# A change to a kernel

A Trainium2 kernel in raw Bass. Each change is traced through the code before it is run; then its result is given, and at the end why.

## The inputs

From the reference program:

~~~python
D_MODEL = 1024
BATCH = 1
SEQ = 512
DEPTH = 2
ROPE_THETA = 10000.0
NORM_EPS = 1e-6
BRANCH_W = D_MODEL // 2
N_BRANCH = 3
GLA_HEADS = 4
GLA_DV = BRANCH_W // GLA_HEADS
GLA_DK = GLA_DV // 2
GLA_RANK = 16
GLA_TAU = 16.0
GLA_CHUNK = 64
GLA_QK_W = GLA_HEADS * GLA_DK
DIFF_HEADS = 4
DIFF_D = BRANCH_W // (2 * DIFF_HEADS)
DIFF_QK_W = DIFF_HEADS * 2 * DIFF_D
DIFF_QBLOCK = 128
DIL_HEADS = 8
DIL_HD = BRANCH_W // DIL_HEADS
DIL_W = DIL_HEADS * DIL_HD
DIL_PATTERNS = ((128, 1), (512, 4), (2048, 16))
DIL_QBLOCK = 64
IN_SPLITS = (
    GLA_QK_W, GLA_QK_W, BRANCH_W, BRANCH_W, GLA_RANK, GLA_RANK,
    DIFF_QK_W, DIFF_QK_W, BRANCH_W, BRANCH_W,
    DIL_W, DIL_W, BRANCH_W, BRANCH_W,
    N_BRANCH * D_MODEL,
)
IN_COLS = sum(IN_SPLITS)
kernel_name = "hybrid_gla_diff_dilated_encoder"
_drawn_inputs = setup_inputs
def setup_inputs(seed: int = 0) -> dict:
    key = jax.random.key(seed)
    ks = jax.random.split(key, 12)
    nrm = jax.random.normal
    return {
        "x": nrm(ks[0], (BATCH, SEQ, D_MODEL), jnp.float32),
        "norm_g": 1.0 + 0.02 * nrm(ks[1], (DEPTH, D_MODEL), jnp.float32),
        "w_in": nrm(ks[2], (DEPTH, D_MODEL, IN_COLS), jnp.float32) * D_MODEL ** -0.5,
        "gla_gate_up": nrm(ks[3], (DEPTH, 2, GLA_RANK, GLA_QK_W), jnp.float32) * GLA_RANK ** -0.5,
        "gla_gate_b": 0.02 * nrm(ks[4], (DEPTH, 2, GLA_QK_W), jnp.float32),
        "gla_norm_g": 1.0 + 0.02 * nrm(ks[5], (DEPTH, GLA_DV), jnp.float32),
        "diff_lambda": 0.1 * nrm(ks[6], (DEPTH, 4, DIFF_D), jnp.float32),
        "diff_norm_g": 1.0 + 0.02 * nrm(ks[7], (DEPTH, 2 * DIFF_D), jnp.float32),
        "w_branch": nrm(ks[8], (DEPTH, N_BRANCH, BRANCH_W, D_MODEL), jnp.float32) * BRANCH_W ** -0.5,
        "w_out": nrm(ks[9], (DEPTH, D_MODEL, D_MODEL), jnp.float32) * D_MODEL ** -0.5,
        "final_norm_g": 1.0 + 0.02 * nrm(ks[10], (D_MODEL,), jnp.float32),
    }
def setup_inputs(seed=0):
    import zlib
    import numpy as np
    out = dict(_drawn_inputs(seed))
    spreads = {}
    factors = {'gla_gate_b': 8.0, 'gla_norm_g': 6.054, 'diff_norm_g': 8.0, 'final_norm_g': 2.918}
    for name, (base, spread) in spreads.items():
        noise = np.random.default_rng([zlib.crc32(name.encode()), seed]).standard_normal(out[name].shape)
        drawn = base * np.exp(spread * noise) if base else spread * noise
        out[name] = __import__('jax').numpy.asarray(drawn.astype(out[name].dtype))
    for name, factor in factors.items():
        out[name] = (out[name] * factor).astype(out[name].dtype)
    return out
~~~

## The kernel

This version passes the check below. Parts that the changes do not touch are left out, as marked.

~~~python
import math
from contextlib import ExitStack
import numpy as np
import concourse.bass as bass
from concourse import mybir
F32 = mybir.dt.float32
F32R = mybir.dt.float32r
U32 = mybir.dt.uint32
ACT = mybir.ActivationFunctionType
ALU = mybir.AluOpType
AX_X = mybir.AxisListType.X
P = 128
DEPTH, S, D = 2, 512, 1024
KT = D // P
QB = S // P
NG = 4
DK, DV = 64, 128
RANK = 16
CH = 64
NC = S // CH
HD = 64
THETA, EPS = 10000.0, 1e-6
PATTERNS = ((128, 1), (512, 4), (2048, 16))
TAU = 16.0
TILES = ["v0", "v1", "v2", "v3", "a", "bq", "bk", "cq", "ck", "ag", "bg", "cg", "m0", "m1", "m2", "m3", "m4", "m5"]
NT = len(TILES)
T = {name: n for n, name in enumerate(TILES)}
UNIT_TILES = TILES[4:]
GU = 3 + len(UNIT_TILES)
ROWS_LAYER = 1 + NG * GU + 12 + 8
BRANCH_ROW, OUT_ROW = 1 + NG * GU, 1 + NG * GU + 12
RAW = 3
LOADS_FIRST = [len([n for n in range(4) if (n + 1) % RAW == s]) for s in range(RAW)]
LOADS_GROUP = [len(range(s, GU, RAW)) for s in range(RAW)]
LOADS_LAYER = [LOADS_FIRST[s] + NG * LOADS_GROUP[s] + len([c for c in range(3, 20) if (c + 2) % RAW == s]) for s in range(RAW)]
assert sum(LOADS_LAYER) == ROWS_LAYER
SLOT = [1, 2, 0, 3, 0, 1, 2, 3, 0, 1, 2, 3, 0, 1, 2, 0, 3]
VALUES = ["bv", "cv", "av"]
assert len(SLOT) == GU and (GU - 3) % RAW == 2
SPLIT = 4
OUT_SLOT = [3, 1, 2, 0]
BRANCH_SLOTS = 3
LAYER_TILES = 1 + NG * NT + 24 + 8
BRANCH_TILE, OUT_TILE = 1 + NG * NT, 1 + NG * NT + 24
FILLERS = ["cg", "m0", "m1", "m2", "m3", "m4", "m5"]
BY_DVE = ["ag", "bg", "cg"]
BY_ACT = [n for n in TILES if n not in BY_DVE]
C_GA, C_GD, C_DL, C_LI, NPAR = 0, 1, 2, 258, 260
class Signal:
    def __init__(self, sem, per, credit=0):
        self.sem, self.per, self.credit = sem, per, credit
    def at(self, n, k):
        return self.sem, n * self.per + (self.credit + k)
class Chain:
    def __init__(self, eng, steps, n):
        self.eng, self.steps, self.n, self.k = eng, steps, n, 0
    def did(self, ins):
        ins.then_inc(self.steps.sem, 1)
        self.k += 1
        return self.k
    def need(self, k):
        self.eng.wait_ge(*self.steps.at(self.n, k))
    def last(self):
        self.need(self.k)
    def close(self):
        assert self.k == self.steps.per, (self.k, self.steps.per)
def arrival(n):
    if n < 4:
        return (n + 1) % RAW, 0, n // RAW + 1
    if n < 4 + GU:
        s = (n - 4) % RAW
        return s, LOADS_GROUP[s], LOADS_FIRST[s] + (n - 4) // RAW + 1
    c = n - BRANCH_ROW
    s = (c + 2) % RAW
    return s, 0, LOADS_FIRST[s] + NG * LOADS_GROUP[s] + c // RAW
def sq_slot(e):
    return 0 if e == 0 else 1 + (e - 1) % 5
def freed_by(u):
    return 4 if u < 3 else T[UNIT_TILES[u - 3]] + 1
def q_of(n, head):
    return 6 * n + head
def high_of(n, head):
    return 6 * n + 2 + head
def low_of(n, head):
    return 6 * n + 4 + head
def unit_of(j):
    return j // 2 if j < 8 else j - 4
def build(nc, x_d, w_d, par_d, up_d, gain_d, cos_d, sin_d, lmask_d, cmask_d, gmask_d, ident_d, out_d, gate_d, xkeep_d):
    with ExitStack() as ctx:
        def sb(name, shape, dt=F32):
            return ctx.enter_context(nc.sbuf_tensor(name, shape, dt))
        def bank(name):
            return ctx.enter_context(nc.psum_tensor(name, [P, S], F32))
        def sig(name, per, credit=0):
            return Signal(ctx.enter_context(nc.semaphore(name)), per, credit)
# ... lines 96 to 100 left out
        hh = sb("hh", [P, KT, S], F32R)
        hl = sb("hl", [P, KT, S], F32R)
        y = sb("y", [P, 3 * NG, S])
        raw_w = sb("raw_w", [P, RAW, 8, P])
        wh = sb("wh", [P, SPLIT, 8, P], F32R)
        wl = sb("wl", [P, SPLIT, 8, P], F32R)
# ... lines 107 to 109 left out
        with nc.sbuf_tensor("group", [P, 3 * NG, S], F32) as group:
# ... lines 111 to 119 left out
        rx, attsum = rr[:, 0, :], rr[:, 1, :]
# ... lines 121 to 129 left out
        six = sb("six", [P, 6, S])
# ... lines 131 to 144 left out
        mean = sb("mean", [P, P], F32R)
        cst = sb("cst", [P, 2])
        gain = sb("gain", [P, (DEPTH + 1) * KT])
        rcol = sb("rcol", [P, QB])
        proj = [bank("proj0"), bank("proj1")]
        score = [bank("score0"), bank("score1")]
        turn = [bank("turn0"), bank("turn1")]
        obank, mbank = bank("obank"), bank("mbank")
# ... lines 153 to 161 left out
        tile_done = sig("tile_done", LAYER_TILES, LAYER_TILES)
        xsum_done = sig("xsum_done", 1)
# ... lines 164 to 173 left out
        xsq_done = sig("xsq_done", KT)
        xr_done = sig("xr_done", 1)
        rx_ready = sig("rx_ready", 1)
        act_pre = sig("act_pre", 1)
        xg_done = sig("xg_done", 3)
# ... lines 179 to 200 left out
        xacc_done = sig("xacc_done", KT - 2, 2 - KT)
# ... lines 202 to 210 left out
        w_ready = sig("w_ready", 12)
        y_read = sig("y_read", 3, 1)
        sq_low_done = sig("sq_low_done", 2)
        s_mean = sig("s_mean", 0)
        dve_grp = sig("dve_grp", 35)
        ab_normed = sig("ab_normed", 1)
        yl_ready = sig("yl_ready", 3 * NG)
        z_read = sig("z_read", 24, 6)
        mixed = sig("mixed", 8, 2)
        dve_mix = sig("dve_mix", 24)
        x_ready = sig("x_ready", 8, 8)
        out_ready = sig("out_ready", 5)
        split_done = sig("split_done", ROWS_LAYER, RAW)
        yh_ab = sig("yh_ab", 2 * NG)
        c_rotated = sig("c_rotated", 1)
        c_parts = sig("c_parts", 1)
        pool_grp = sig("pool_grp", 3)
        out_pool = sig("out_pool", 3)
        pool_high = sig("pool_high", ROWS_LAYER)
        swapped = sig("swapped", 2 * 64)
        gstored = [sig(f"gstored{s}", 3 * 16, 16) for s in range(2)]
        x_kept = sig("x_kept", 16)
        x_back = sig("x_back", 16)
        gloaded = [sig(f"gloaded{s}", 4 * 16) for s in range(2)]
        s_out = sig("s_out", 16)
        block = ctx.enter_context(nc.Block())
        def free_of(name, L, i):
            if name in BY_DVE:
                return dve_free.at(L, len(BY_DVE) * i + (BY_DVE.index(name) + 1))
            return act_free.at(L, len(BY_ACT) * i + (BY_ACT.index(name) + 1))
        def high_of_y(L, k):
            return yh_ab.at(L, k + 1) if k < 2 * NG else yh_c.at(L, k - 2 * NG + 1)
        tbanks = score + [obank]
        def uh(k):
            return yh[:, k, :]
        def ul(k):
            return yh[:, KT + k, :] if k < 4 else yl[:, (3, 4, 5, 9)[k - 4], :]
        def gain_of(n, k):
            return gain[:, n * KT + k:n * KT + k + 1]
        def rows_of(head):
            return slice(HD * head, HD * head + HD)
        def low_parts(eng, t, n, head):
            own, other = rows_of(head), rows_of(1 - head)
            return eng.tensor_tensor(yh[other, q_of(n, head):low_of(n, head) + 1:4, :], t[own, 0:2, :],
                                     yh[own, q_of(n, head):high_of(n, head) + 1:2, :].bitcast(F32), ALU.subtract)
        def apart(eng):
            eng.sem_inc(s_passed.sem, 1)
        @block.sync
        def _(sp):
            for n in range(4):
                t = slice(2 * n, 2 * n + 2)
                sp.dma_start(x[:, t, :], x_d[:, t, :]).then_inc(s_x[n].sem, 16)
            def unit(L, row, slot):
                sp.dma_start(raw_w[:, slot, :, :], w_d[L * ROWS_LAYER + row, :, :].rearrange(
                    "p (t c) -> p t c", c=P)).then_inc(loaded[slot].sem, 16)
            for L in range(DEPTH):
                sp.wait_ge(*y_read.at(L * NG, 0))
                sp.dma_start(par[:, :], par_d[L, :, :]).then_inc(s_par.sem, 16)
                for n in range(RAW if L == 0 else 0, RAW + 1):
                    sp.wait_ge(*split_done.at(L, n + 1 - RAW))
                    unit(L, n, arrival(n)[0])
                if L:
                    sp.wait_ge(*x_ready.at(L, 0))
                    sp.dma_start(xkeep_d, x[:, :, :]).then_inc(x_kept.sem, 16)
                with sp.Fori(0, NG) as i:
                    sp.wait_ge(*soft_ready.at(L * NG + i, 0))
                    sp.dma_start(up[:, :], up_d[L * NG + i, :, :]).then_inc(s_up.sem, 16)
                    for j in range(GU):
                        last = 4 + j - RAW if j >= RAW else 4 + max(n for n in range(GU) if n % RAW == j) - GU
                        sp.wait_ge(*split_done.at(L, i * GU + (last + 1)))
                        unit(L, i * GU + (4 + j), arrival(4 + j)[0])
                for row in range(BRANCH_ROW + RAW, ROWS_LAYER):
                    sp.wait_ge(*split_done.at(L, row - RAW + 1))
                    unit(L, row, arrival(row)[0])
                    if row == BRANCH_ROW + 8:
                        sp.wait_ge(*tile_done.at(L, BRANCH_TILE + 1))
                        if L:
                            sp.wait_ge(*x_kept.at(0, 16))
                        sp.dma_start(x[:, :, :], xkeep_d if L else x_d).then_inc(x_back.sem, 16)
            for k in (3, 0, 4, 5, 1, 6, 7, 2):
                if k >= 3:
                    sp.wait_ge(*out_ready.at(0, k - 2))
                else:
                    sp.wait_ge(*out_pool.at(0, k + 1))
                sp.dma_start(out_d[:, k, :], y[:, k, :]).then_inc(s_out.sem, 16)
            sp.wait_ge(*s_out.at(0, 16 * KT))
        @block.gpsimd
        def _(pool):
            pool.sem_inc(split_done.sem, RAW)
            def split_high(L, i, n, slot, free):
                s, per_group, count = arrival(n)
                src = raw_w[:, s, :, :]
                pool.wait_ge(*loaded[s].at(L, 16 * (i * per_group + count)))
                pool.wait_ge(*tile_done.at(L, free))
                apart(pool)
                pool.tensor_scalar(wh[:, slot, :, :], src, 1.0, 1.0, ALU.mult, ALU.mult).then_inc(pool_high.sem, 1)
            def split_low(L, i, n, slot):
                src = raw_w[:, arrival(n)[0], :, :]
                pool.wait_ge(*pool_high.at(L, i * GU + (n + 1)))
                apart(pool)
                for k in range(0, KT, KT // 2):
                    half = slice(k, k + KT // 2)
                    ins = pool.tensor_tensor(wl[:, slot, half, :], src[:, half, :], wh[:, slot, half, :].bitcast(F32), ALU.subtract)
                ins.then_inc(split_done.sem, 1)
            def split(L, i, n, slot, free):
                split_high(L, i, n, slot, free)
                split_low(L, i, n, slot)
            for L in range(DEPTH):
                pool.wait_ge(*loaded[arrival(0)[0]].at(L, 16 * arrival(0)[2]))
                pool.wait_ge(*tile_done.at(L, OUT_TILE + 5 - LAYER_TILES))
                apart(pool)
                pool.tensor_scalar(wh[:, OUT_SLOT[0], :, :], raw_w[:, arrival(0)[0], :, :], 1.0, 1.0, ALU.mult, ALU.mult).then_inc(pool_high.sem, 1)
                pool.wait_ge(*pool_high.at(L, 1))
                apart(pool)
                rest_cols = slice(2 * RANK, 4 * RANK)
                pool.tensor_tensor(wh[:, OUT_SLOT[0], :, rest_cols], raw_w[:, arrival(0)[0], :, rest_cols],
                                   wh[:, OUT_SLOT[0], :, rest_cols].bitcast(F32), ALU.subtract).then_inc(split_done.sem, 1)
                if L == 0:
                    for n in range(1, 4):
# ... lines 330 to 336 left out
                def tiles(i):
                    G = L * NG + i
                    grp = Chain(pool, pool_grp, G)
                    for u in range(4, GU):
                        if u == 3 + UNIT_TILES.index("m1"):
# ... lines 342 to 346 left out
                            apart(pool)
                            pool.tensor_tensor(raw[:, :, :], raw[:, :, :], rot[:, :, :], ALU.add).then_inc(c_rotated.sem, 1)
                        if u == 3 + UNIT_TILES.index("m2"):
                            pool.wait_ge(*qk_high.at(G, 4))
                            pool.wait_ge(*split_done.at(L, i * GU + (u + 1)))
                            apart(pool)
                            grp.did(low_parts(pool, raw, 1, 0))
# ... lines 354 to 367 left out
                tiles(NG - 1)
                for c in range(12):
                    if c == BRANCH_SLOTS:
                        pool.wait_ge(*ab_normed.at((L + 1) * NG, 0))
                        apart(pool)
                        for k in range(2 * NG):
                            pool.tensor_scalar(yh[:, k, :], y[:, k, :], 1.0, 1.0, ALU.mult, ALU.mult).then_inc(yh_ab.sem, 1)
                    last = (NG - 1) * NT + 1 + freed_by(GU - 4 + c) if c < BRANCH_SLOTS else BRANCH_TILE + 2 * (c - BRANCH_SLOTS + 1)
                    split(L, 0, BRANCH_ROW + c, SLOT[c % BRANCH_SLOTS], last)
                for o in range(8):
                    last = BRANCH_TILE if o == 0 else BRANCH_TILE + 2 * (9 + o) if o < SPLIT else OUT_TILE + o - SPLIT + 1
                    split(L, 0, OUT_ROW + o, OUT_SLOT[o % SPLIT], last)
            for k in range(3):
                pool.wait_ge(*rx_ready.at(DEPTH, 1))
                pool.wait_ge(*xg_done.at(0, k + 1))
                apart(pool)
                pool.tensor_tensor(y[:, k, :], x[:, k, :], rx, ALU.mult).then_inc(out_pool.sem, 1)
        @block.scalar
        def _(act):
            act.sem_inc(act_free.sem, 2)
            act.sem_inc(wt_ready.sem, 1)
            act.sem_inc(soft_ready.sem, 1)
            for s in range(2):
                act.sem_inc(gstored[s].sem, 16)
            act.dma_start(gain[:, :], gain_d).then_inc(s_gain.sem, 16)
            for n in range(RAW):
                slot = arrival(n)[0]
                act.dma_start(raw_w[:, slot, :, :], w_d[n, :, :].rearrange("p (t c) -> p t c", c=P)).then_inc(loaded[slot].sem, 16)
            act.wait_ge(*s_init.at(0, 1))
            def high_unscaled(n, e):
                act.wait_ge(*x_ready.at(n - 1, e + 1))
                act.activation(uh(e), x[:, e, :], ACT.Copy, scale=gain_of(n, e)).then_inc(uh_ready.sem, 1)
            def square_of_x(n, e):
                act.wait_ge(*x_ready.at(n - 1, e + 1))
                if e >= 6:
                    act.wait_ge(*(xacc_done.at(n, e - 5) if n else xpart_done.at(0, e - 4)))
                act.activation(six[:, sq_slot(e), :], x[:, e, :], ACT.Square).then_inc(xsq_done.sem, 1)
            def rsqrt_of_x(n):
                act.wait_ge(*(xsum_done.at(n - 1, 1) if n else xpart_done.at(0, KT)))
                act.activation(rx, mbank[:, :], ACT.Ln, bias=cst[:, 0:1], scale=P / D).then_inc(act_pre.sem, 1)
                act.wait_ge(*act_pre.at(n, 1))
                act.activation(mbank[:, :], rx, ACT.Exp, scale=-0.5).then_inc(xr_done.sem, 1)
                act.activation(rx, rx, ACT.Exp, scale=-0.5).then_inc(rx_ready.sem, 1)
            for e in range(KT):
                act.wait_ge(*s_x[e // 2].at(0, 16))
# ... lines 413 to 419 left out
            for L in range(DEPTH):
                rsqrt_of_x(L)
                def high_scaled(*tiles):
                    for k in tiles:
                        act.wait_ge(*t_ready.at(L, k + 1))
                        act.activation(hh[:, k, :], tbanks[k % 3][:, :], ACT.Copy).then_inc(hh_ready.sem, 1)
                high_scaled(0, 1, 2, 3, 4, 5)
                def load_gates(d):
                    for s in range(2):
                        act.wait_ge(*gstored[s].at((L + 1) * NG, 0))
                    act.dma_start(gates[:, d % 2, :, :], gate_d[3 * d:3 * d + 3, :, :].rearrange(
                        "g p s -> p g s")).then_inc(gloaded[d % 2].sem, 16)
                def group(i, first):
                    G = L * NG + i
                    grp = Chain(act, act_grp, G)
                    def have(name):
                        act.wait_ge(*tile_done.at(L, i * NT + (T[name] + 2)))
                    def free(ins):
                        return ins.then_inc(act_free.sem, 1)
                    def values_out(b):
                        have(f"v{b}")
                        free(act.activation(v[:, b, :], proj[b % 2][:, 0:3 * P], ACT.Copy, scale=rcol[:, b:b + 1] if first else 1.0))
# ... lines 442 to 459 left out
                    def unrotated(m, name):
                        have(name)
                        free(act.activation((raw_b if name[0] == "b" else raw)[:, m, :], proj[T[name] % 2][:, :], ACT.Copy, scale=(HD ** -0.5, 1.0)[m]))
                    def decays():
                        act.wait_ge(*cum_ready.at(G, 1))
                        act.activation(qhat, cum, ACT.Exp, scale=1 / TAU).then_inc(decay_done.sem, 1)
                        act.activation(rest, rest, ACT.Exp, scale=1 / TAU).then_inc(decay_done.sem, 1)
                        act.activation(decay[:, :], total[:, :], ACT.Exp, scale=1 / TAU).then_inc(decay_done.sem, 1)
                        act.wait_ge(*decay_done.at(G, 1))
                        act.activation(cum, cum, ACT.Exp, scale=-1 / TAU).then_inc(decay_done.sem, 1)
                    def gla_rows():
                        have("a")
                        up_rows, low_rows = slice(0, DK), slice(DK, P)
                        for m, src in enumerate((up_rows, low_rows)):
                            for dst in (up_rows, low_rows):
                                ins = act.activation(raw[dst, m, :], proj[T["a"] % 2][src, :], ACT.Copy, scale=(DK ** -0.5, 1.0)[m])
                        free(ins)
# ... lines 477 to 489 left out
                    def high_parts(n):
                        act.wait_ge(*(b_rotated, c_rotated)[n].at(G, 1))
                        t = (w, raw)[n]
                        for head in range(2):
                            own = rows_of(head)
                            act.activation(yh[own, q_of(n, head):high_of(n, head) + 1:2, :], t[own, 0:2, :], ACT.Copy).then_inc(qk_high.sem, 1)
                    def copy_rows(n, tile, head, src):
                        other = rows_of(1 - src)
                        act.dma_start(yh[other, tile(n, head), :].bitcast(F32), yh[rows_of(src), tile(n, head), :].bitcast(F32)).then_inc(copied[n].sem, 16)
                    def copy_high(n):
                        act.wait_ge(*qk_high.at(G, 2 * n + 2))
                        for head in range(2):
                            copy_rows(n, high_of, head, head)
                    def copy_low(n):
                        act.wait_ge(*(b_parts, c_parts)[n].at(G, 1))
                        for head in range(2):
                            copy_rows(n, low_of, head, 1 - head)
                    def swap_halves(key):
                        act.wait_ge(*free_of(key, L, i))
                        src, dst = (raw_b, rot_b) if key[0] == "b" else (raw, rot)
                        for a in range(4):
                            b = a ^ 1
                            act.dma_start(dst[32 * a:32 * a + 32, :, :], src[32 * b:32 * b + 32, :, :]).then_inc(swapped.sem, 16)
# ... lines 513 to 525 left out
                    def tanh_gate(k, name):
                        have(name)
                        act.activation(sg[:, k, :], proj[T[name] % 2][:, :], ACT.Tanh, scale=0.5).then_inc(tanh_done.sem, 1)
                    def merge_gate(m):
                        have(f"m{m}")
                        act.wait_ge(*gstored[m % 2].at(G, 16 * (m // 2)))
                        free(act.activation(gstage[:, m % 2, :], proj[T[f"m{m}"] % 2][:, :], ACT.Tanh, scale=0.5))
                        act.wait_ge(*free_of(f"m{m}", L, i))
                        act.dma_start(gate_d[i * 6 + m, :, :], gstage[:, m % 2, :]).then_inc(gstored[m % 2].sem, 16)
                    def exp(j):
                        act.wait_ge(*max_ready.at(G, j + 1))
                        if j >= 4:
                            act.wait_ge(*w_ready.at(G, unit_of(j - 4) + 1))
                        src, k = (score[j % 2][:, :], 1.0) if j < 8 else (sneg[:, j % 2, :], -1.0)
                        act.activation(probs[:, j % 4, :], src, ACT.Exp, bias=negmax[:, j:j + 1], scale=k,
                                       accum_out=sums[:, j:j + 1]).then_inc(exp_done.sem, 1)
                    def turned(u):
                        act.wait_ge(*turn_done.at(G, u + 1))
                        if u == 4:
                            act.wait_ge(*out_done.at(G, 3))
                        q = (u if u < 4 else (u - 4) // 2) * P
                        act.activation((wt if u < 4 or u % 2 == 0 else wt1)[:, :, q:q + P], turn[u % 2][:, :].rearrange("p (k q) -> p k q", k=QB),
                                       ACT.Copy).then_inc(wt_ready.sem, 1)
# ... lines 549 to 568 left out
                    act.wait_ge(*out_done.at(G, 3))
                    act.activation(sqb[:, :], obank[:, :], ACT.Square).then_inc(sq_done.sem, 1)
                    act.wait_ge(*out_done.at(G, 2))
                    act.activation(sq_high, obank[:, :], ACT.Square).then_inc(sq_high_done.sem, 1)
                    for u in range(4, 10):
                        exp(u + 6)
                        turned(u)
                        if u == 5:
# ... lines 577 to 581 left out
                            grp.last()
                            act.activation(rr[:, :, :], rr[:, :, :], ACT.Exp, scale=-0.5).then_inc(r_done.sem, 1)
                        if u == 7:
                            merge_gate(3)
# ... lines 586 to 592 left out
                with act.Fori(1, NG) as i:
                    group(i, False)
                act.wait_ge(*y_read.at((L + 1) * NG, 0))
                load_gates(0)
                load_gates(1)
                for k in range(2 * NG, 3 * NG):
                    act.activation(yh[:, k, :], y[:, k, :], ACT.Copy).then_inc(yh_c.sem, 1)
                for d in range(2, KT):
                    act.wait_ge(*mixed.at(L, d - 1))
                    load_gates(d)
                for s in range(2):
                    act.wait_ge(*gloaded[s].at(L + 1, 0))
                for e in range(KT):
                    square_of_x(L + 1, e)
                    if L + 1 < DEPTH:
                        high_unscaled(L + 1, e)
                    elif e < 3:
                        act.wait_ge(*xsq_done.at(DEPTH, e + 1))
                        act.activation(x[:, e, :], x[:, e, :], ACT.Copy, scale=gain_of(DEPTH, e)).then_inc(xg_done.sem, 1)
            rsqrt_of_x(DEPTH)
        @block.vector
        def _(dve):
            dve.sem_inc(y_read.sem, 1)
            dve.sem_inc(z_read.sem, 6)
            dve.sem_inc(x_ready.sem, 8)
            dve.sem_inc(mixed.sem, 2)
            for t, val in ((att[:, 0, 0:P], 1 / P), (cst[:, 0:1], EPS), (cst[:, 1:2], 1.0),
                           (state[:, :, :], 0.0)):
                last = dve.memset(t, val)
            last.then_inc(s_init.sem, 1)
            dve.wait_ge(*s_init.at(0, 1))
            dve.tensor_copy(mean[:, :], att[:, 0, 0:P]).then_inc(s_mean.sem, 1)
            dve.wait_ge(*s_mean.at(0, 1))
            dve.memset(att[:, :, :], 0.0).then_inc(s_mean.sem, 1)
            dve.wait_ge(*s_mean.at(0, 2))
            def add_square(n, e):
                dve.wait_ge(*xsq_done.at(n, e + 1))
                if e >= 2:
                    dve.wait_ge(*xacc_done.at(n, e - 1))
                dve.tensor_tensor(six[:, 0, :], six[:, 0, :], six[:, sq_slot(e), :], ALU.add).then_inc(xacc_done.sem, 1)
            def low_unscaled(n, e):
                dve.wait_ge(*uh_ready.at(n, e + 1))
                dve.scalar_tensor_tensor(ul(e), x[:, e, :], gain_of(n, e), uh(e).bitcast(F32), ALU.mult, ALU.subtract).then_inc(ul_ready.sem, 1)
            for e in range(KT):
                low_unscaled(0, e)
            def normed(n, k, dst):
                return dve.scalar_tensor_tensor(dst, x[:, k, :], gain_of(n, k), mbank[:, :], ALU.mult, ALU.mult)
            for L in range(DEPTH):
                chain = Chain(dve, dve_pre, L)
                dve.wait_ge(*xr_done.at(L, 1))
                def low_part(k):
                    dve.wait_ge(*hh_ready.at(L, k + 1))
                    dve.tensor_tensor(hl[:, k, :], tbanks[k % 3][:, :], hh[:, k, :].bitcast(F32), ALU.subtract).then_inc(hl_ready.sem, 1)
                for k in range(KT):
                    if k >= 3:
                        dve.wait_ge(*hl_ready.at(L, k - 2))
                    normed(L, k, tbanks[k % 3][:, :]).then_inc(t_ready.sem, 1)
                    if k:
                        low_part(k - 1)
                low_part(KT - 1)
                dve.wait_ge(*tile_done.at(L, 1))
                dve.wait_ge(*rx_ready.at(L, 1))
                dve.tensor_tensor(low[:, :], turn[1][0:4 * RANK, :], rx[0:4 * RANK, :], ALU.mult).then_inc(low_ready.sem, 1)
                dve.wait_ge(*s_const.at(1, 0))
                apart(dve)
                def lambda_sums():
                    dve.wait_ge(*s_par.at(L, 16))
                    dl = par[:, C_DL:C_DL + 4 * HD].rearrange("p (n d) -> p n d", n=4)
                    apart(dve)
                    chain.did(dve.tensor_tensor_reduce(junk[:, :], dl[:, 0, :], dl[:, 1, :], 1.0, 0.0, ALU.mult, ALU.add, sc[:, 0:1]))
                    chain.last()
                    apart(dve)
                    chain.did(dve.tensor_tensor_reduce(junk[:, :], dl[:, 2, :], dl[:, 3, :], 1.0, 0.0, ALU.mult, ALU.add, sc[:, 1:2]))
                def lambda_scales():
                    dve.wait_ge(*lam_exp.at(L, 1))
                    chain.did(dve.tensor_tensor(sc[:, 2:3], sc[:, 1:2], sc[:, 0:1], ALU.subtract))
                    chain.last()
                    chain.did(dve.tensor_tensor(sc[:, 2:3], sc[:, 2:3], par[:, C_LI:C_LI + 1], ALU.subtract))
                    chain.did(dve.tensor_scalar(sc[:, 3:4], par[:, C_GA:C_GA + 1], 0.5, None, ALU.mult))
                    chain.did(dve.tensor_scalar(sc[:, 4:5], par[:, C_GD:C_GD + 1], par[:, C_LI + 1:C_LI + 2], 0.5, ALU.mult, ALU.mult))
                    chain.last()
                    chain.close()
                    apart(dve)
                def group(i, first):
                    G = L * NG + i
                    grp = Chain(dve, dve_grp, G)
                    dve.wait_ge(*wt_ready.at(G, 0))
                    def have(name):
                        dve.wait_ge(*tile_done.at(L, i * NT + (T[name] + 2)))
                    def free(ins):
                        return ins.then_inc(dve_free.sem, 1)
# ... lines 684 to 716 left out
                    def silu(k, name):
                        dve.wait_ge(*tanh_done.at(G, k + 1))
                        free(dve.scalar_tensor_tensor(sg[:, k, :], sg[:, k, :], 1.0, proj[T[name] % 2][:, :], ALU.add, ALU.mult))
# ... lines 720 to 729 left out
                    def row_max(j):
                        dve.wait_ge(*score_done.at(G, j + 1))
                        if j < 8:
                            dve.tensor_reduce(negmax[:, j:j + 1], score[j % 2][:, :], AX_X, ALU.max, negate=True).then_inc(max_ready.sem, 1)
                        else:
                            b = (j - 8) // 2
                            if j >= 10:
                                dve.wait_ge(*exp_done.at(G, j - 1))
                            apart(dve)
                            dve.tensor_tensor_reduce(sneg[:, j % 2, :], score[j % 2][:, :], lmask[:, S - P - P * b:2 * S - P - P * b], -1.0, 3.0e38,
                                                     ALU.add, ALU.min, negmax[:, j:j + 1]).then_inc(max_ready.sem, 1)
# ... lines 741 to 745 left out
                    def update(n):
                        return (mbank if n % 2 else turn[1])[:, (n // 2) * DV:(n // 2 + 1) * DV]
# ... lines 748 to 805 left out
                    dve.wait_ge(*out_done.at(G, 5))
                    dve.scalar_tensor_tensor(y[:, 2 * NG + i, :], mbank[:, :], 0.5, sg[:, 2, :], ALU.mult, ALU.mult).then_inc(y_read.sem, 1)
                    dve.wait_ge(*y_read.at(G, 3))
                    grp.close()
# ... lines 810 to 816 left out
                for d in range(KT):
                    dve.wait_ge(*gloaded[d % 2].at(L, 16 * (d // 2 + 1)))
                    for g in range(3):
                        zt = 3 * d + g
                        dve.wait_ge(*tile_done.at(L, BRANCH_TILE + zt + 1))
                        if g == 0 and d:
                            dve.wait_ge(*mixed.at(L, d))
                        dst = za[:, 0, :] if g == 0 else za[:, 1, :]
                        if g == 2:
                            mix.last()
                        dve.scalar_tensor_tensor(dst, gates[:, d % 2, g, :], 1.0, zbanks[zt % 6][:, :], ALU.add, ALU.mult).then_inc(z_read.sem, 1)
                        if g == 1:
                            dve.wait_ge(*z_read.at(L, zt + 1))
                            mix.did(dve.tensor_tensor(za[:, 0, :], za[:, 0, :], za[:, 1, :], ALU.add))
                    dve.wait_ge(*z_read.at(L, 3 * d + 3))
                    mix.did(dve.tensor_tensor(hh[:, d, :], za[:, 0, :], za[:, 1, :], ALU.add))
                    mix.did(dve.tensor_tensor(za[:, 0, :], za[:, 0, :], za[:, 1, :], ALU.add))
                    mix.last()
                    dve.tensor_tensor(hl[:, d, :], za[:, 0, :], hh[:, d, :].bitcast(F32), ALU.subtract).then_inc(mixed.sem, 1)
                mix.close()
                dve.wait_ge(*x_back.at(L, 16))
                for e in range(KT):
                    dve.wait_ge(*tile_done.at(L, OUT_TILE + e + 1))
                    dve.scalar_tensor_tensor(x[:, e, :], proj[e % 2][:, :], 0.5, x[:, e, :], ALU.mult, ALU.add).then_inc(x_ready.sem, 1)
                    if L + 1 < DEPTH:
                        low_unscaled(L + 1, e)
                    if 1 <= e < KT - 1:
                        add_square(L + 1, e)
                dve.wait_ge(*x_ready.at(L + 1, 0))
                apart(dve)
            dve.wait_ge(*xr_done.at(DEPTH, 1))
            for k in range(3, KT):
                normed(DEPTH, k, y[:, k, :]).then_inc(out_ready.sem, 1)
        @block.tensor
        def _(pe):
            pe.sem_inc(tile_done.sem, LAYER_TILES)
            pe.wait_ge(*s_mean.at(0, 1))
            def x_mean_rest(n):
                pe.wait_ge(*xacc_done.at(n, KT - 2))
                pe.matmul(mbank[:, :], mean[:, :].bitcast(F32), six[:, sq_slot(0), :], start=True, stop=False)
            def x_mean_last(n):
                pe.wait_ge(*xsq_done.at(n, KT))
                pe.matmul(mbank[:, :], mean[:, :].bitcast(F32), six[:, sq_slot(KT - 1), :], start=False, stop=True).then_inc(xsum_done.sem, 1)
            def x_mean_part(k):
                pe.wait_ge(*xsq_done.at(0, k + 1))
                last = pe.matmul(mbank[:, :], mean[:, :].bitcast(F32), six[:, sq_slot(k), :], start=(k == 0), stop=(k == KT - 1))
                last.then_inc(xpart_done.sem, 1)
                return last
            def product(dst, slot, ks):
                for k in ks:
                    for a, b in ((wh, hh), (wh, hl), (wl, hh)):
                        last = pe.matmul(dst, a[:, slot, k, :], b[:, k, :], start=(k == 0 and a is wh and b is hh),
                                         stop=(k == KT - 1 and a is wl))
                return last
            for L in range(DEPTH):
                def low_rank(ks):
                    for k in ks:
                        pe.wait_ge(*uh_ready.at(L, k + 1))
                        pe.matmul(turn[1][:, :], wh[:, OUT_SLOT[0], k, :], uh(k), start=(k == 0), stop=False)
                        pe.wait_ge(*ul_ready.at(L, k + 1))
                        last = pe.matmul(turn[1][:, :], wh[:, OUT_SLOT[0], k, :], ul(k), start=False, stop=(k == KT - 1))
                    return last
                def first_values():
                    def part(b, k, x_part, w_part, start, stop):
                        return pe.matmul(proj[b][:, 0:3 * P], x_part[:, P * b:P * b + P], w_part[:, 0:3, k, :], start=start, stop=stop)
# ... lines 882 to 887 left out
                    for b in range(2):
                        for k in range(KT):
                            pe.wait_ge(*ul_ready.at(L, k + 1))
                            part(b, k, ul(k), wh, False, False)
                    low_rank(range(4 if L else 0, KT)).then_inc(tile_done.sem, 1)
                    pe.wait_ge(*s_const.at(1, 0))
                    pe.wait_ge(*rx_ready.at(L, 1))
# ... lines 895 to 912 left out
                def group(i, first):
                    G = L * NG + i
                    def arrived(u):
                        pe.wait_ge(*split_done.at(L, i * GU + (u + 2)))
                    def bank_free(t):
                        if t >= 2:
                            pe.wait_ge(*free_of(TILES[t - 2], L, i))
                        else:
                            pe.wait_ge(*act_free.at(L, len(BY_ACT) * i + (t - 1)))
                    def project(name, ks=range(KT)):
                        t, u = T[name], 3 + UNIT_TILES.index(name)
                        if 0 in ks:
                            arrived(u)
                            bank_free(t)
                        last = product(proj[t % 2][:, :], SLOT[u], ks)
                        if KT - 1 in ks:
                            last.then_inc(tile_done.sem, 1)
                    filled = 0
                    def fill(steps):
                        nonlocal filled
                        while steps:
                            tile, k = divmod(filled, KT)
                            n = min(steps, KT - k)
                            project(FILLERS[tile], range(k, k + n))
                            filled, steps = filled + n, steps - n
                    def x_high(k):
                        return uh(k) if first else hh[:, k, :]
                    def x_low(k):
                        return ul(k) if first else hl[:, k, :]
                    def gate():
                        pe.wait_ge(*s_up.at(G, 16))
                        pe.matmul(turn[0][:, :], up[0:4 * RANK, 0:P], low[:, :], start=True, stop=True).then_inc(gate_done.sem, 1)
# ... lines 945 to 997 left out
                    def turn_weights(u):
                        pe.wait_ge(*w_ready.at(G, u + 1))
                        if u >= 2:
                            pe.wait_ge(*wt_ready.at(G, u - 1))
                        for k in range(QB):
                            last = pe.transpose(turn[u % 2][:, P * k:P * k + P], w[:, u % 2, P * k:P * k + P], ident[:, :])
                        last.then_inc(turn_done.sem, 1)
                    def values(ready, done, *products):
                        pe.wait_ge(*wt_ready.at(G, ready))
                        for k in range(QB):
                            for dst, cols, weights in products:
                                last = pe.matmul(dst, v[:, k, cols], weights[:, k, :], start=(k == 0), stop=(k == QB - 1))
                        last.then_inc(done.sem, 1)
                    def mean_of(dst, n):
                        pe.wait_ge(*sq_low_done.at(G, n))
                        pe.matmul(dst[:, :], mean[:, :], sq_high, start=True, stop=False)
                        pe.matmul(dst[:, :], mean[:, :], sq_low, start=False, stop=True).then_inc(out_done.sem, 1)
# ... lines 1015 to 1054 left out
                with pe.Fori(0, 2) as half:
                    for c in range(6):
                        pe.wait_ge(*split_done.at(L, half * 6 + (BRANCH_ROW + c + 1)))
                        for is_low in range(2):
                            for zt in (2 * c, 2 * c + 1):
# ... lines 1060 to 1066 left out
                                        last = pe.matmul(zbanks[zt % 6][:, :], a[:, SLOT[c % BRANCH_SLOTS], n, :], (yl if is_low else yh)[:, b, :],
                                                         start=(k == 0 and a is wh and not is_low), stop=(k == NG - 1 and is_low == 1))
                                if is_low:
                                    last.then_inc(tile_done.sem, 1)
                pe.wait_ge(*act_free.at(L + 1, 0))
                for e in range(2):
                    pe.wait_ge(*split_done.at(L, OUT_ROW + e + 1))
                    for k in range(KT - 1):
                        if e == 0:
                            pe.wait_ge(*mixed.at(L, k + 1))
                        product(proj[e][:, :], OUT_SLOT[e % SPLIT], [k])
                pe.wait_ge(*mixed.at(L, KT))
                for e in range(KT):
                    if e >= 2:
                        pe.wait_ge(*split_done.at(L, OUT_ROW + e + 1))
                        pe.wait_ge(*x_ready.at(L, e - 1))
                    product(proj[e % 2][:, :], OUT_SLOT[e % SPLIT], range(KT) if e >= 2 else [KT - 1]).then_inc(tile_done.sem, 1)
            x_mean_rest(DEPTH)
            x_mean_last(DEPTH)
def tables():
    half = HD // 2
    inv = (1.0 / THETA ** (np.arange(0, HD, 2, dtype=np.float32) / HD)).astype(np.float32)
    ang = np.arange(S, dtype=np.float32)[:, None] * inv[None, :]
    lane = np.arange(P) % half
    sign = np.where(np.arange(P) % HD < half, -1.0, 1.0).astype(np.float32)
    cos = np.cos(ang)[:, lane].T
    sin = np.sin(ang)[:, lane].T * sign[:, None]
    ahead = np.arange(P)[:, None] + (S - P) - np.arange(2 * S - P)[None, :]
    count = np.zeros(ahead.shape, np.int64)
    for window, dil in PATTERNS:
        count += (ahead % dil == 0) & (np.abs(ahead) // dil <= window // (2 * dil))
    logs = np.where(count > 0, np.log(np.maximum(count, 1)), -1e30).astype(np.float32)
    t = np.arange(S) % CH
    cmask = np.ones((P, S), np.float32)
    cmask[:DK, t == 0] = 0
    cmask[DK:, t == CH - 1] = 0
    a, b = np.arange(P)[:, None], np.arange(P)[None, :]
    same = a // CH == b // CH
    gmask = np.stack([same & (a <= b), same & (a >= b)], 1).astype(np.uint32)
    return [np.ascontiguousarray(t) for t in (cos.astype(np.float32), sin.astype(np.float32), logs, cmask, gmask,
                                              np.eye(P, dtype=np.float32))]
def columns():
    names = ["aq", "ak", "av", "ag", "lf", "lb", "bq", "bk", "bv", "bg", "cq", "ck", "cv", "cg", "m"]
    widths = [256, 256, 512, 512, 16, 16] + [512] * 8 + [3072]
    starts = np.cumsum([0] + widths[:-1])
    return dict(zip(names, starts.tolist()))
def stream(w_in, w_branch, w_out):
    at = columns()
# ... lines 1115 to 1129 left out
        for u, cols in enumerate(order[GU * i:GU * i + GU]):
# ... lines 1131 to 1138 left out
def decay_projections(gate_up, gate_b):
    out = np.zeros((DEPTH, NG, P, P + 1), np.float32)
    for hd in range(NG):
        for d in range(2):
            c = DK * d
            for half in range(2):
                r = 2 * RANK * half + RANK * d
                out[:, hd, r:r + RANK, c:c + DK] = gate_up[:, d, :, DK * hd:DK * hd + DK]
            out[:, hd, c:c + DK, P] = gate_b[:, d, DK * hd:DK * hd + DK]
    return out.reshape(DEPTH * NG, P, P + 1)
def parameters(gla_g, diff_lambda, diff_g):
    out = np.zeros((DEPTH, P, NPAR), np.float32)
    out[:, :, C_GA] = gla_g
    out[:, :, C_GD] = diff_g
    out[:, :, C_DL:C_DL + 4 * HD] = diff_lambda.reshape(DEPTH, 1, -1)
    for layer in range(DEPTH):
        init = 0.8 - 0.6 * math.exp(-0.3 * layer)
        out[layer, :, C_LI] = init
        out[layer, :, C_LI + 1] = 1.0 - init
    return out
def kernel(x, norm_g, w_in, gla_gate_up, gla_gate_b, gla_norm_g, diff_lambda, diff_norm_g, w_branch, w_out, final_norm_g):
# ... lines 1160 to 1174 left out
    args = [nc.dram_tensor(n, a.shape, mybir.dt.from_np(a.dtype), kind="ExternalInput").ap() for n, a in arrays.items()]
    out = nc.dram_tensor("out_t", (P, KT, S), F32, kind="ExternalOutput").ap()
    gate_scratch = nc.dram_tensor("gate_scratch", (3 * KT, P, S), F32, kind="Internal").ap()
    x_scratch = nc.dram_tensor("x_scratch", (P, KT, S), F32, kind="Internal").ap()
# ... lines 1179 to 1182 left out
~~~

## The check

Each version is built for the chip and then run in the instruction-level simulator with its race detector on. The run must end, and the outputs must be finite and agree with the reference within bounds. A version can fail by a data race, a semaphore race, a deadlock, NaN or inf, wrong values, a read of memory that it has not written, or a refusal by the build. The simulator fills memory that was never written with NaN and refuses most reads of bytes that still belong to an earlier tile.

## Change 1, to the kernel above

~~~diff
--- before.py
+++ after.py
@@ -220,6 +220,8 @@
         dve_mix = sig("dve_mix", 24)
         x_ready = sig("x_ready", 8, 8)
         out_ready = sig("out_ready", 5)
+        std_done = sig("std_done", 1)
+        inv_done = sig("inv_done", 1)
         split_done = sig("split_done", ROWS_LAYER, RAW)
         yh_ab = sig("yh_ab", 2 * NG)
         c_rotated = sig("c_rotated", 1)
@@ -241,6 +243,8 @@
         def high_of_y(L, k):
             return yh_ab.at(L, k + 1) if k < 2 * NG else yh_c.at(L, k - 2 * NG + 1)
         tbanks = score + [obank]
+        halves = [slice(0, S // 2), slice(S // 2, S)]
+        last_out, last_mean = [proj[1], score[0]], [mbank, turn[0]]
         def uh(k):
             return yh[:, k, :]
         def ul(k):
@@ -287,13 +291,14 @@
                         if L:
                             sp.wait_ge(*x_kept.at(0, 16))
                         sp.dma_start(x[:, :, :], xkeep_d if L else x_d).then_inc(x_back.sem, 16)
-            for k in (3, 0, 4, 5, 1, 6, 7, 2):
-                if k >= 3:
-                    sp.wait_ge(*out_ready.at(0, k - 2))
-                else:
-                    sp.wait_ge(*out_pool.at(0, k + 1))
-                sp.dma_start(out_d[:, k, :], y[:, k, :]).then_inc(s_out.sem, 16)
-            sp.wait_ge(*s_out.at(0, 16 * KT))
+            for h, cols in enumerate(halves):
+                for k, n in ((3, 2), (0, 2), (5, 2), (7, 1), (2, 1)):
+                    if k >= 3:
+                        sp.wait_ge(*out_ready.at(h, k + n - 3))
+                    else:
+                        sp.wait_ge(*out_pool.at(h, k + n))
+                    sp.dma_start(out_d[:, k:k + n, cols], y[:, k:k + n, cols]).then_inc(s_out.sem, 16)
+            sp.wait_ge(*s_out.at(0, 16 * 10))
         @block.gpsimd
         def _(pool):
             pool.sem_inc(split_done.sem, RAW)
@@ -377,11 +382,12 @@
                 for o in range(8):
                     last = BRANCH_TILE if o == 0 else BRANCH_TILE + 2 * (9 + o) if o < SPLIT else OUT_TILE + o - SPLIT + 1
                     split(L, 0, OUT_ROW + o, OUT_SLOT[o % SPLIT], last)
-            for k in range(3):
-                pool.wait_ge(*rx_ready.at(DEPTH, 1))
-                pool.wait_ge(*xg_done.at(0, k + 1))
-                apart(pool)
-                pool.tensor_tensor(y[:, k, :], x[:, k, :], rx, ALU.mult).then_inc(out_pool.sem, 1)
+            for h, cols in enumerate(halves):
+                for k in range(3):
+                    pool.wait_ge(*rx_ready.at(DEPTH + h, 1))
+                    pool.wait_ge(*xg_done.at(0, k + 1))
+                    apart(pool)
+                    pool.tensor_tensor(y[:, k, cols], x[:, k, cols], rx[:, cols], ALU.mult).then_inc(out_pool.sem, 1)
         @block.scalar
         def _(act):
             act.sem_inc(act_free.sem, 2)
@@ -602,14 +608,21 @@
                     load_gates(d)
                 for s in range(2):
                     act.wait_ge(*gloaded[s].at(L + 1, 0))
-                for e in range(KT):
+                for e in range(KT if L + 1 < DEPTH else KT - 1):
                     square_of_x(L + 1, e)
                     if L + 1 < DEPTH:
                         high_unscaled(L + 1, e)
                     elif e < 3:
                         act.wait_ge(*xsq_done.at(DEPTH, e + 1))
                         act.activation(x[:, e, :], x[:, e, :], ACT.Copy, scale=gain_of(DEPTH, e)).then_inc(xg_done.sem, 1)
-            rsqrt_of_x(DEPTH)
+            act.wait_ge(*xacc_done.at(DEPTH, KT - 6))
+            for h, cols in enumerate(halves):
+                act.wait_ge(*x_ready.at(DEPTH - 1, KT + h))
+                act.activation(six[:, sq_slot(KT - 1), cols], x[:, KT - 1, cols], ACT.Square).then_inc(xsq_done.sem, 1)
+                act.wait_ge(*xsum_done.at(DEPTH - 1 + h, 1))
+                act.activation(last_mean[h][:, cols], last_mean[h][:, cols], ACT.Sqrt, bias=cst[:, 0:1], scale=P / D).then_inc(std_done.sem, 1)
+                act.wait_ge(*inv_done.at(h, 1))
+                act.activation(rx[:, cols], last_mean[h][:, cols], ACT.Copy).then_inc(rx_ready.sem, 1)
         @block.vector
         def _(dve):
             dve.sem_inc(y_read.sem, 1)
@@ -835,18 +848,36 @@
                     dve.tensor_tensor(hl[:, d, :], za[:, 0, :], hh[:, d, :].bitcast(F32), ALU.subtract).then_inc(mixed.sem, 1)
                 mix.close()
                 dve.wait_ge(*x_back.at(L, 16))
-                for e in range(KT):
+                for e in range(KT if L + 1 < DEPTH else KT - 1):
                     dve.wait_ge(*tile_done.at(L, OUT_TILE + e + 1))
                     dve.scalar_tensor_tensor(x[:, e, :], proj[e % 2][:, :], 0.5, x[:, e, :], ALU.mult, ALU.add).then_inc(x_ready.sem, 1)
                     if L + 1 < DEPTH:
                         low_unscaled(L + 1, e)
                     if 1 <= e < KT - 1:
                         add_square(L + 1, e)
-                dve.wait_ge(*x_ready.at(L + 1, 0))
-                apart(dve)
-            dve.wait_ge(*xr_done.at(DEPTH, 1))
-            for k in range(3, KT):
-                normed(DEPTH, k, y[:, k, :]).then_inc(out_ready.sem, 1)
+                if L + 1 < DEPTH:
+                    dve.wait_ge(*x_ready.at(L + 1, 0))
+                    apart(dve)
+            def last_update(h):
+                dve.wait_ge(*tile_done.at(DEPTH - 1, OUT_TILE + KT + h))
+                dve.scalar_tensor_tensor(x[:, KT - 1, halves[h]], last_out[h][:, halves[h]], 0.5, x[:, KT - 1, halves[h]],
+                                         ALU.mult, ALU.add).then_inc(x_ready.sem, 1)
+            def last_inverse(h):
+                dve.wait_ge(*std_done.at(h, 1))
+                dve.reciprocal(last_mean[h][:, halves[h]], last_mean[h][:, halves[h]]).then_inc(inv_done.sem, 1)
+            def last_normed(h, *tiles):
+                dve.wait_ge(*inv_done.at(h, 1))
+                dve.wait_ge(*x_ready.at(DEPTH - 1, KT + h))
+                for k in tiles:
+                    dve.scalar_tensor_tensor(y[:, k, halves[h]], x[:, k, halves[h]], gain_of(DEPTH, k), last_mean[h][:, halves[h]],
+                                             ALU.mult, ALU.mult).then_inc(out_ready.sem, 1)
+            last_update(0)
+            last_inverse(0)
+            last_normed(0, 3)
+            last_update(1)
+            last_normed(0, 4, 5, 6, 7)
+            last_inverse(1)
+            last_normed(1, 3, 4, 5, 6, 7)
         @block.tensor
         def _(pe):
             pe.sem_inc(tile_done.sem, LAYER_TILES)
@@ -1076,13 +1107,32 @@
                             pe.wait_ge(*mixed.at(L, k + 1))
                         product(proj[e][:, :], OUT_SLOT[e % SPLIT], [k])
                 pe.wait_ge(*mixed.at(L, KT))
-                for e in range(KT):
+                for e in range(KT if L + 1 < DEPTH else KT - 1):
                     if e >= 2:
                         pe.wait_ge(*split_done.at(L, OUT_ROW + e + 1))
                         pe.wait_ge(*x_ready.at(L, e - 1))
                     product(proj[e % 2][:, :], OUT_SLOT[e % SPLIT], range(KT) if e >= 2 else [KT - 1]).then_inc(tile_done.sem, 1)
-            x_mean_rest(DEPTH)
-            x_mean_last(DEPTH)
+            def last_product(h, ks):
+                for k in ks:
+                    for a, b in ((wh, hh), (wh, hl), (wl, hh)):
+                        last = pe.matmul(last_out[h][:, halves[h]], a[:, OUT_SLOT[(KT - 1) % SPLIT], k, :], b[:, k, halves[h]],
+                                         start=(k == 0 and a is wh and b is hh), stop=(k == KT - 1 and a is wl))
+                return last
+            def last_square_sum(h, slot, first):
+                return pe.matmul(last_mean[h][:, halves[h]], mean[:, :].bitcast(F32), six[:, slot, halves[h]], start=first, stop=not first)
+            pe.wait_ge(*split_done.at(DEPTH - 1, OUT_ROW + KT))
+            pe.wait_ge(*x_ready.at(DEPTH - 1, KT - 2))
+            last_product(0, range(KT)).then_inc(tile_done.sem, 1)
+            last_product(1, range(KT // 4))
+            pe.wait_ge(*xacc_done.at(DEPTH, KT - 2))
+            for h in range(2):
+                last_square_sum(h, sq_slot(0), True)
+            last_product(1, range(KT // 4, KT // 2))
+            pe.wait_ge(*xsq_done.at(DEPTH, KT))
+            last_square_sum(0, sq_slot(KT - 1), False).then_inc(xsum_done.sem, 1)
+            last_product(1, range(KT // 2, KT)).then_inc(tile_done.sem, 1)
+            pe.wait_ge(*xsq_done.at(DEPTH, KT + 1))
+            last_square_sum(1, sq_slot(KT - 1), False).then_inc(xsum_done.sem, 1)
 def tables():
     half = HD // 2
     inv = (1.0 / THETA ** (np.arange(0, HD, 2, dtype=np.float32) / HD)).astype(np.float32)
~~~

### Trace

1. Hunks in order.
   - New semaphores `std_done` and `inv_done`, one count per half.
   - New names `halves`, `last_out = [proj[1], score[0]]` and `last_mean = [mbank, turn[0]]`.
   - SP: ten output DMAs on `y`/`out_d`, final count 160.
   - Pool: six half-width products into `y[:, 0:3]`, gated by `rx_ready` and `xg_done`.
   - ACT: in the last layer tile 7 is squared by halves; `Sqrt` in place in `last_mean[h]`, then a copy to `rx`. `rsqrt_of_x(DEPTH)` goes.
   - DVE: tile 7 is updated by halves, reciprocal in place in PSUM, half-width normed outputs. The `xr_done` wait and the last layer's `x_ready` wait with `apart` go.
   - PE: out tile 7 by halves into `proj[1]` and `score[0]`, square sums into `mbank` and `turn[0]`.

2. Output DMAs. `out_ready.at(h, k + n - 3)` is 5h + 2, 5h + 4, 5h + 5 for (3,2), (5,2), (7,1). DVE writes half 0 as 3, then 4..7, and half 1 as 3..7, so counts 2, 4, 5 cover tiles {3,4}, {5,6}, {7}. `out_pool.at(h, 2)` and `at(h, 3)` are 3h + 2 and 3h + 3, matching Pool's order 0, 1, 2. Five pieces per half tile the output exactly, and 10 * 16 = 160. Closed.

3. PE counts. In layer 1, tiles e = 0..6 bring `tile_done` to OUT_TILE + 7. `last_product(0, ...)` gives OUT_TILE + 8 and `last_product(1, ...)` gives OUT_TILE + 9. `last_update(h)` waits for OUT_TILE + KT + h, which is those two values. `x_ready` receives 7, then 8 and 9, which ACT takes as `KT + h`. Closed.

4. Is tile 7's weight slot ready, and is `proj[1]` free? `OUT_SLOT[7 % 4]` is 0, and `split_done.at(1, OUT_ROW + 8)` is the count of split o = 7. The previous user of `proj[1]` is e = 5, whose read is the sixth `x_ready`, and `x_ready.at(DEPTH - 1, KT - 2)` asks for 6. Closed.

5. Are `score[0]`, `mbank` and `turn[0]` free? The definition of `zbanks` is left out. Its readers are printed: every `z_read` of layer 1 precedes the eighth `mixed`, and PE passes `mixed.at(L, KT)` before this tail. The only other uses of these banks belong to the group phases before it. No printed line leaves a later reader.

6. Accumulation flags. Could one group's start clear another's bits? The Trainium skill's PSUM page says a first matmul clears the whole bank on the quadrants it writes. The open groups are `score[0]` (half 1 of tile 7), `mbank` and `turn[0]`, three different banks, and `proj[1]` is complete by then. `last_product(1)` has its start only at k = 0, with k = 0,1, then 2,3, then 4..7, stop at k = 7. Each mean has slot 0 with start and slot 2 with stop. Closed.

7. Squares. `xacc_done.at(2, k)` is 12 - 6 + k = 6 + k. `sq_slot(7)` is 1 + 6 % 5 = 2, shared with e = 2. `add_square(2, 2)` is the second accumulate, and ACT waits for `KT - 6 = 2`. `six[:, 0, :]` is complete at 6, which PE awaits. `xsq_done` receives 7, 8, 9 beyond 16, and PE waits for 8 and 9. The sums of half 0 therefore use tiles 0..6 from slot 0 and tile 7 from slot 2. Closed.

8. Remaining counts. `xsum_done.at(1 + h, 1)` is 2 and 3; the layer-1 norm supplied 1 and the two new stops supply 2 and 3. `std_done` and `inv_done` are 1 and 2. `rx_ready.at(2 + h, 1)` is 3 and 4, after two from `rsqrt_of_x`. Each has a single incrementing engine.

9. Is there a cycle? PE product 0 leads to DVE `last_update(0)`, then ACT square 0, PE sum 0, ACT `Sqrt`, DVE `last_inverse(0)`. PE sum 0 waits on nothing from half 1. DVE then runs `last_normed(0, 3)` and `last_update(1)`, which needs only PE's product 1, issued after sum 0. ACT copies `rx`, then squares half 1, PE sums it, and `Sqrt` and reciprocal follow. DVE's tiles 4..7 of half 0 need counts already met. No cycle.

10. Values and legality. The mean matrix holds 1/128, and scale P/D = 1/8 gives 1/1024. EPS is the bias, `Sqrt` then reciprocal gives the same factor as the old exponential of the logarithm. `scalar_tensor_tensor` has one tensor from PSUM and one from SBUF; `reciprocal` has one input and writes fp32. These are legal by the PSUM page. Pool touches only SBUF. `x` tiles 0..2 are scaled by `xg_done` before Pool reads them, and `rx` halves are disjoint.

11. Do two engines meet in a bank during the tail? First PE against the others. While DVE reads `proj[1]`, PE writes `score[0]`, `mbank` or `turn[0]`. ACT's `Sqrt` on `mbank` follows PE's stop there, and PE never returns to `mbank`. DVE's read of `score[0]` follows the final product. The `Sqrt` on `turn[0]` follows the last PE instruction. All separated by bank or by semaphore.

12. Now ACT against DVE. `Sqrt` is ordered before `reciprocal` by `std_done`, and `reciprocal` before later users by `inv_done`. Two users then start from that one count. ACT runs:
   `act.wait_ge(*inv_done.at(h, 1))`
   `act.activation(rx[:, cols], last_mean[h][:, cols], ACT.Copy)`
   DVE runs:
   `dve.wait_ge(*inv_done.at(h, 1))`
   then `scalar_tensor_tensor(... last_mean[h][:, halves[h]] ...)`.
   Does another wait part them? For h = 0, DVE's second wait is `x_ready.at(1, 8)`, already met because ACT's square of half 0 needed it. DVE never waits on `rx_ready`. ACT waits on no `out_ready` before the copy. Both therefore read columns 0:256 of `mbank` on all 128 partitions with nothing between them. For h = 1 both read `turn[0]`, columns 256:512; `x_ready` 9 is also long met.

13. Is a pair of reads harmless? The bytes are stable, so no value is being rewritten. The PSUM page of the Trainium skill, however, counts ScalarE-read with VectorE-read on one bank and quadrant as a collision, reports the error with wrong data, and requires a guard per bank and quadrant. The removed code did not do this: `rsqrt_of_x` wrote `mbank`, signalled `xr_done`, and formed `rx` from `rx` in SBUF while DVE read `mbank`. The new copy brings ACT back into the bank at the moment DVE enters it.

14. Weighing. Counts, slots, flags, values and operands close, and no deadlock appears. What remains is the unordered ACT and DVE pair on `mbank`, repeated on `turn[0]`. Both engines wake on the same increment, so overlap is expected rather than rare. The doubt is whether the race detector treats two reads as a bank conflict; if it reports only pairs with a write, this version passes. The forecast is a PSUM bank conflict, first on `mbank` at h = 0.

Verdict before the run: it fails with a data race (chance of passing: 42 in 100).

### Result

The version failed with a data race.

~~~text
PsumBankConflict: PSUM bank conflict (core 0): DVE READ(mbank) and the earlier Activation READ(mbank) both use PSUM bank 7, partitions 0-31, and nothing orders them: the earlier instruction is Activation instruction #825 and engine DVE is only synchronized with Activation instructions through #824.
Prior Instruction I-3138 : ACT Activation wait:S[inv_done]>=1 out=[dt.float32@group_set+5120:[[6144, 128], [1, 256]]] in=[dt.float32@mbank_set:[[512, 128], [1, 256]], 0, 1, 0] func=ActivationFunctionType.Copy  update:S[rx_ready]++1
Current Instruction I-4796 : DVE TensorScalarPtr wait:S[x_ready]>=24 out=[dt.float32@y_set+1536:[[6144, 128], [1, 256]]] in=[dt.float32@big_set+1536:[[4096, 128], [1, 256]], dt.float32@gain_set+19:[[24, 128], [1, 1]], dt.float32@mbank_set:[[512, 128], [1, 256]]] op0=AluOpType.mult reverse0=False op1=AluOpType.mult reverse1=False apply_transpose=False is_tensor_scalar_addr=False is_scalar_tensor_tensor=True is_tensor_tensor_scan=False negate_second_output=False  update:S[out_ready]++1
~~~

## Trying a fix

Step 12 already found this fault. The message's ACT instruction #825 is its Copy of `mbank` behind `inv_done` 1; the DVE read behind `x_ready` 24 is `last_normed(0, 3)`, synchronized only through #824. Bank 7 needs an ACT-to-DVE order, and `turn[0]` the same; `rx_ready` 3 and 4 supply it.

~~~diff
--- before.py
+++ after.py
@@ -868,4 +868,5 @@
             def last_normed(h, *tiles):
                 dve.wait_ge(*inv_done.at(h, 1))
+                dve.wait_ge(*rx_ready.at(DEPTH + h, 1))
                 dve.wait_ge(*x_ready.at(DEPTH - 1, KT + h))
                 for k in tiles:
~~~

The wait asks for `rx_ready` 3 or 4, raised by ACT's copy of the same half, so both shared banks are ordered. The copy needs only `inv_done`, issued by DVE before the wait, so no cycle arises. ACT raises 4 after 3, which keeps the semaphore safe. ACT never returns to `mbank`. The remaining risk is a hidden fault in half 1, or in the accuracy of `Sqrt`; both look smaller than the cure. Chance of passing: 86 in 100.

The patched version passed the check.

The pass confirms that `rx_ready` counts 3 and 4, waited for in `last_normed`, order both pairs of reads; the patched version was not run on a chip. It cures the fault. The overlap of the copy with DVE's normed products is given up, and `last_update(1)` now also queues behind the first copy. The `inv_done` wait beside the new one is redundant. Reading `rx` from SBUF in `last_normed`, behind the same wait, would mend it too.

## Why change 1 failed

The deciding rule is on the Trainium skill's PSUM page: ScalarE and VectorE may not be in one bank and quadrant at the same time, even if both only read. The check enforces it as a demand for order. A chip is harmed too, since that page records `PSUM_COLLISION` and mostly wrong data for such a pair. Before the change, ACT's last access to `mbank` came before `xr_done`, and `rx` was formed outside the bank.

The trace in hindsight. The trace's forecast was right. Step 12 decided it by finding that `inv_done` released both readers and that `x_ready.at(1, 8)` parted nothing; step 13 supplied the rule. Step 5 is false where it says "The only other uses of these banks belong to the group phases before it": `rsqrt_of_x` and `normed` use `mbank` at the start of a layer, and `tbanks` puts `score[0]` into the normed tiles there. Those uses precede the tail, so its closing stands. Step 5 also rested on the left-out definition of `zbanks`. Step 12 is false where it says "DVE never waits on `rx_ready`": DVE waits for `rx_ready.at(L, 1)` at the start of each layer. Those counts are 1 and 2, below the tail's 3 and 4, so they do not order the copy and the finding stands. Step 9 is false where it says that product 1 is issued after sum 0: its k = 0..3 are issued before the closing sum of half 0, and only k = 4..7, whose last matmul raises `tile_done`, come after it. None of these waits on half 1, so no cycle follows. The first result settles step 14's doubt: the checker reports read against read. The same pair on `turn[0]`, foreseen for h = 1, is not in the message; the patched version orders it as well.

To carry over. When a change lets ScalarE copy a result out of a PSUM bank, list every access that VectorE or TensorE makes to that bank, whichever semaphore count releases it, and require an order between the two engines per bank and quadrant even if both only read.
